# Inverse-root normalisation moved to the Vector engine (diagonal extraction, bit-level seed, TensorE broadcast), and the depthwise convolution split into two accumulators

A Trainium2 kernel in raw Bass, reviewed for correctness before it was run.

## The reference

~~~python
import math
import jax, jax.numpy as jnp
from jax import lax
import numpy as np
D_MODEL = 1024
BATCH = 1
SEQ = 512
DEPTH = 2
EPS = 1e-6
N_EVEN = (DEPTH + 1) // 2
N_ODD = DEPTH // 2
A_WIDTH = D_MODEL // 2
A_GROUPS = 8
CONV_A_WIDTH = 31
B_WIDTH = D_MODEL // 2
B_HEADS = 4
B_HEAD_DIM = B_WIDTH // B_HEADS
CHUNK = 128
EVEN_IN = 2 * A_WIDTH + 2 * B_WIDTH
EVEN_MIX = A_WIDTH + B_WIDTH
C_WIDTH = D_MODEL
CONV_C_WIDTH = 3
ODD_IN = 3 * C_WIDTH
PEER_HEADS = 8
N_KEYS = 128
N_EXPERTS = N_KEYS * N_KEYS
D_KEY = 256
D_KEY_HALF = D_KEY // 2
PEER_TOPK = 16
PEER_CHUNK = 128
kernel_name = "hybrid_conv_gmlp_shortconv_peer_adaln"
def rms_norm(x, g):
    xf = x.astype(jnp.float32)
    y = xf * lax.rsqrt(jnp.mean(xf * xf, axis=-1, keepdims=True) + EPS)
    return (y * g.astype(jnp.float32)).astype(x.dtype)
def layer_norm(x, g, b):
    xf = x.astype(jnp.float32)
    mu = jnp.mean(xf, axis=-1, keepdims=True)
    var = jnp.mean(jnp.square(xf - mu), axis=-1, keepdims=True)
    y = (xf - mu) * lax.rsqrt(var + EPS)
    return (y * g.astype(jnp.float32) + b.astype(jnp.float32)).astype(x.dtype)
def causal_dwconv(x, w):
    k, ch = w.shape
    return lax.conv_general_dilated(
        x, w.astype(x.dtype)[:, None, :], window_strides=(1,), padding=[(k - 1, 0)],
        dimension_numbers=("NWC", "WIO", "NWC"), feature_group_count=ch)
def modulate(h, shift, scale):
    return h * (1.0 + scale[:, None, :]) + shift[:, None, :]
def conv_gmlp_mixer(h, w_in, conv_w, conv_b, cln_g, cln_b, gln_g, gln_b, ws, bs, w_out):
    bsz, seq, _ = h.shape
    z = h @ w_in.astype(h.dtype)
    za, zb = z[..., :2 * A_WIDTH], z[..., 2 * A_WIDTH:]
    a = za[..., :A_WIDTH] * jax.nn.sigmoid(za[..., A_WIDTH:])
    a = causal_dwconv(a, conv_w) + conv_b.astype(h.dtype)
    a = jax.nn.silu(layer_norm(a, cln_g, cln_b))
    zb = jax.nn.gelu(zb, approximate=False)
    u, v = zb[..., :B_WIDTH], zb[..., B_WIDTH:]
    v = layer_norm(v, gln_g, gln_b)
    v = v.reshape(bsz, seq // CHUNK, CHUNK, B_HEADS, B_HEAD_DIM)
    causal = jnp.tril(jnp.ones((CHUNK, CHUNK), dtype=bool))
    ws_m = jnp.where(causal[None], ws, 0.0).astype(h.dtype)
    mixed = jnp.einsum("hts,bnshc->bnthc", ws_m, v) + bs.T.astype(h.dtype)[None, None, :, :, None]
    bout = u * mixed.reshape(bsz, seq, B_WIDTH)
    return jnp.concatenate([a, bout], axis=-1) @ w_out.astype(h.dtype)
def short_conv_mixer(h, w_in, conv_w, w_out):
    z = h @ w_in.astype(h.dtype)
    gb, gc, xin = z[..., :C_WIDTH], z[..., C_WIDTH:2 * C_WIDTH], z[..., 2 * C_WIDTH:]
    y = gb * causal_dwconv(gc * xin, conv_w)
    return y @ w_out.astype(h.dtype)
def peer(h, wq, subkeys, u_tab, v_tab):
    bsz, seq, d = h.shape
    sk = subkeys.astype(jnp.float32)
    def chunk_fn(hc):
        t = hc.shape[0]
        q = (hc @ wq.astype(hc.dtype)).reshape(t, PEER_HEADS, 2, D_KEY_HALF).astype(jnp.float32)
        s = jnp.einsum("thpk,pnk->thpn", q, sk)
        s1, i1 = lax.top_k(s[:, :, 0], PEER_TOPK)
        s2, i2 = lax.top_k(s[:, :, 1], PEER_TOPK)
        cand = (s1[..., :, None] + s2[..., None, :]).reshape(t, PEER_HEADS, PEER_TOPK * PEER_TOPK)
        best, j = lax.top_k(cand, PEER_TOPK)
        e = (jnp.take_along_axis(i1, j // PEER_TOPK, axis=-1) * N_KEYS
             + jnp.take_along_axis(i2, j % PEER_TOPK, axis=-1))
        gate = jax.nn.softmax(best, axis=-1)
        ue = u_tab[e].astype(hc.dtype)
        act = jax.nn.gelu(jnp.einsum("thkd,td->thk", ue, hc).astype(jnp.float32), approximate=False)
        ve = v_tab[e].astype(hc.dtype)
        return jnp.einsum("thk,thkd->td", (gate * act).astype(hc.dtype), ve)
    out = lax.map(chunk_fn, h.reshape(-1, PEER_CHUNK, d))
    return out.reshape(bsz, seq, d)
def setup_inputs(seed: int = 0) -> dict:
    key = jax.random.key(seed)
    ks = jax.random.split(key, 32)
    f32 = jnp.float32
    nrm = lambda k, shape, s: jax.random.normal(k, shape, f32) * s
    D = D_MODEL
    return {
        "x": nrm(ks[0], (BATCH, SEQ, D), 1.0),
        "c": nrm(ks[1], (BATCH, D), 1.0),
        "mod_w": nrm(ks[2], (DEPTH, D, 6 * D), 0.5 * D ** -0.5),
        "mod_b": nrm(ks[3], (DEPTH, 6 * D), 0.02),
        "norm1_g": 1.0 + nrm(ks[4], (DEPTH, D), 0.02),
        "norm2_g": 1.0 + nrm(ks[5], (DEPTH, D), 0.02),
        "ev_w_in": nrm(ks[6], (N_EVEN, D, EVEN_IN), D ** -0.5),
        "ev_conv_w": nrm(ks[7], (N_EVEN, CONV_A_WIDTH, A_WIDTH), CONV_A_WIDTH ** -0.5),
        "ev_conv_b": nrm(ks[8], (N_EVEN, A_WIDTH), 0.02),
        "ev_cln_g": 1.0 + nrm(ks[9], (N_EVEN, A_WIDTH), 0.02),
        "ev_cln_b": nrm(ks[10], (N_EVEN, A_WIDTH), 0.02),
        "ev_gln_g": 1.0 + nrm(ks[11], (N_EVEN, B_WIDTH), 0.02),
        "ev_gln_b": nrm(ks[12], (N_EVEN, B_WIDTH), 0.02),
        "ev_ws": nrm(ks[13], (N_EVEN, B_HEADS, CHUNK, CHUNK), CHUNK ** -0.5),
        "ev_bs": nrm(ks[14], (N_EVEN, B_HEADS, CHUNK), 0.02),
        "ev_w_out": nrm(ks[15], (N_EVEN, EVEN_MIX, D), EVEN_MIX ** -0.5),
        "od_w_in": nrm(ks[16], (N_ODD, D, ODD_IN), D ** -0.5),
        "od_conv_w": nrm(ks[17], (N_ODD, CONV_C_WIDTH, C_WIDTH), CONV_C_WIDTH ** -0.5),
        "od_w_out": nrm(ks[18], (N_ODD, C_WIDTH, D), C_WIDTH ** -0.5),
        "pk_wq": nrm(ks[19], (DEPTH, D, PEER_HEADS * D_KEY), D ** -0.5),
        "pk_subkeys": nrm(ks[20], (DEPTH, 2, N_KEYS, D_KEY_HALF), D_KEY_HALF ** -0.5),
        "pk_u": nrm(ks[21], (DEPTH, N_EXPERTS, D), D ** -0.5),
        "pk_v": nrm(ks[22], (DEPTH, N_EXPERTS, D), 1.0),
        "final_g": 1.0 + nrm(ks[23], (D,), 0.02),
    }
def reference(x, c, mod_w, mod_b, norm1_g, norm2_g, ev_w_in, ev_conv_w, ev_conv_b, ev_cln_g,
              ev_cln_b, ev_gln_g, ev_gln_b, ev_ws, ev_bs, ev_w_out, od_w_in, od_conv_w, od_w_out,
              pk_wq, pk_subkeys, pk_u, pk_v, final_g):
    c_act = jax.nn.silu(c)
    for l in range(DEPTH):
        mod = c_act @ mod_w[l].astype(c.dtype) + mod_b[l].astype(c.dtype)
        sh1, sc1, g1, sh2, sc2, g2 = jnp.split(mod.astype(x.dtype), 6, axis=-1)
        h = modulate(rms_norm(x, norm1_g[l]), sh1, sc1)
        i = l // 2
        if l % 2 == 0:
            y = conv_gmlp_mixer(h, ev_w_in[i], ev_conv_w[i], ev_conv_b[i], ev_cln_g[i], ev_cln_b[i],
                                ev_gln_g[i], ev_gln_b[i], ev_ws[i], ev_bs[i], ev_w_out[i])
        else:
            y = short_conv_mixer(h, od_w_in[i], od_conv_w[i], od_w_out[i])
        x = x + g1[:, None, :] * y
        h = modulate(rms_norm(x, norm2_g[l]), sh2, sc2)
        x = x + g2[:, None, :] * peer(h, pk_wq[l], pk_subkeys[l], pk_u[l], pk_v[l])
    return rms_norm(x, final_g)
_drawn_inputs = setup_inputs
def setup_inputs(seed=0):
    import zlib
    import numpy as np
    out = dict(_drawn_inputs(seed))
    spreads = {}
    factors = {'ev_cln_g': 3.003,
     'ev_cln_b': 3.17,
     'ev_gln_g': 3.475,
     'ev_gln_b': 3.734,
     'ev_bs': 3.338,
     'final_g': 2.901}
    for name, (base, spread) in spreads.items():
        noise = np.random.default_rng([zlib.crc32(name.encode()), seed]).standard_normal(out[name].shape)
        drawn = base * np.exp(spread * noise) if base else spread * noise
        out[name] = __import__('jax').numpy.asarray(drawn.astype(out[name].dtype))
    for name, factor in factors.items():
        out[name] = (out[name] * factor).astype(out[name].dtype)
    return out
~~~

## The kernel before

This version passed the check below.

Parts that the change does not touch are left out, as marked.

~~~python
from contextlib import ExitStack
import numpy as np
import concourse.bass as bass
from concourse import mybir
F32 = mybir.dt.float32
F32R = mybir.dt.float32r
BF16 = mybir.dt.bfloat16
U32 = mybir.dt.uint32
I32 = mybir.dt.int32
ALU = mybir.AluOpType
ACT = mybir.ActivationFunctionType
AX_X = mybir.AxisListType.X
P = 128
D = 1024
KC = D // P
T = 512
EPS = 1e-6
AC = 512 // P
TAPS = 31
HEADS = 8
TOPK = 16
NK = 128
TB = T // P
LOWEST = -3.0e38
MOD = 2 * 6 * KC
MOD_A = 2 * KC
MOD_G = KC
MOD_B = MOD_G + 2 * KC
MOD_C = MOD - MOD_A - MOD_B
MOD_B_RING = 4
MOD_C_ROUNDS = MOD_C // 2
EV_IN, EV_OUT, OD_IN, OD_OUT = 16, KC, 3 * KC, KC
Q_TILES, EXPERT_TILES = 2 * HEADS, NK
BASE = {}
EVAC = {}
# ... lines 36 to 42 left out
TILES = _g
RING = 4
assert all(b % RING == 0 for b in BASE.values()) and MOD_A % RING == 0
TILES_PER_BLOCK = 12
GROUP = 8
HALF = 64
TAIL_TILES = EXPERT_TILES - TB * TILES_PER_BLOCK - T // GROUP
ROWS = [(a, TOPK // (a + 1)) for a in range(TOPK // 2)]
OFFS = np.cumsum([0] + [n for _, n in ROWS]).tolist()
NCAND = OFFS[-1] + TOPK // 2
COLS = {}
# ... lines 54 to 59 left out
NCOLS = _c
def build(nc, stream, mod_rows, x_in, c_in, cols_in, sk_in, ws_in, bs_in, out, act_dram, gate_dram):
    with ExitStack() as ctx:
        def sb(name, shape, dt=F32):
            return ctx.enter_context(nc.sbuf_tensor(name, shape, dt))
        def sem(name):
            return ctx.enter_context(nc.semaphore(name))
        ps = [ctx.enter_context(nc.psum_tensor(f"bank{i}", [P, 512], F32)) for i in range(8)]
# ... lines 68 to 90 left out
        best_e = sb("best_e", [P, HEADS, TOPK])
        expert = sb("expert", [P, HEADS * TOPK], I32)
        expert_i = sb("expert_i", [P, HEADS * TOPK], I32)
        expert_j = sb("expert_j", [P, HEADS * TOPK], I32)
        i_f = sb("i_f", [P, HEADS * TOPK])
        j_f = sb("j_f", [P, HEADS * TOPK])
# ... lines 97 to 101 left out
        gain = sb("gain", [P, 4, KC])
        sk = sb("sk", [P, 2, 2, NK])
        ws = sb("ws", [P, AC, P])
        bs = sb("bs", [P, AC, P])
        ones = sb("ones", [P, P])
        ident = sb("ident", [P, P])
        iota_i = sb("iota_i", [P, P], I32)
        iota_bf = sb("iota_bf", [P, P], BF16)
        iota_f = sb("iota_f", [P, P])
        def part(at, *dims):
            n = int(np.prod(dims))
            v = shared[:, at:at + n]
            if len(dims) == 2:
                return v.rearrange("p (a b) -> p a b", a=dims[0])
            if len(dims) == 3:
                return v.rearrange("p (a b c) -> p a b c", a=dims[0], b=dims[1])
            return v
        sq = part(0, KC, T)
        PAD = TAPS - 1
        z = part(0, 4, T)
        a_pad = part(2048, AC, T + PAD + 2)
        conv = part(4224, AC, T)
        v_c = part(6272, AC, T)
        u_c = part(8320, AC, T)
        v_tok = part(10368, AC, T)
        z_more = part(12416, 4, T)
        ln_sq = [part(12416, AC, T), part(2048, AC, T)]
        ln_bank = [4, 5]
        zc = part(0, 4, T)
        m_pad = part(2048, 2, T + 4)
        y_c = part(4096, KC, T)
        y_slot = part(12416, 2, T)
        q = part(0, Q_TILES, T)
        work = part(0, 2 * HEADS, NK)
        work2 = part(2048, 2 * HEADS, NK)
        pick = part(4096, TOPK, NCAND)
        scores = part(8192, TB, 2 * HEADS, NK)
        gate_st = part(0, 2, NK, HALF)
        g_ring = part(0, RING, T)
        prod = part(2048, 2, T)
        mod_c_ring = part(4096, 2, D)
        mod_b_ring = [oh_j[:].rearrange("p a b c d -> p (a b c d)").bitcast(F32)[:, i * D:(i + 1) * D] for i in range(3)]
        mod_b_ring.append(oh_i[:].rearrange("p a b c -> p (a b c)").bitcast(F32))
        stat = act_ring
        ld = [sem(f"ld{i}") for i in range(RING)]
        act_st = [sem(f"act_st{i}") for i in range(RING)]
        act_ld = [sem(f"act_ld{i}") for i in range(RING)]
        g_ld = [sem(f"g_ld{i}") for i in range(RING)]
        mod_b_ld = [sem(f"mod_b_ld{i}") for i in range(MOD_B_RING)]
        mod_c_ld = [sem(f"mod_c_ld{i}") for i in range(2)]
        g_st = [sem(f"g_st{i}") for i in range(2)]
        names = ("inputs c_in consts mod_a_done mod_b_done mod_c_done c_ready mod_ready hi_ready lo_ready tile_done evac hh_ready hl_ready "
                 "x_ready sq_ready ssum var_ready sd_ready t_ready glu_done act_chain dve_chain pool_chain "
                 "conv_done ln_mm ln_sqd ln_var ln_sd ln_t ln_out v_tr v_tok_ready mixed mixed_read bout "
                 "top_step out_ready stored sc_mm sc_ev topk exp_in exp_out tr_mm tr_read "
                 "oh_ready g_mm g_ev p_ready ph_ready pl_ready z_free").split()
        S = {n: sem(n) for n in names}
        def col(name, i):
            return cols[:, COLS[name] + i:COLS[name] + i + 1]
        def modc(l, which, k):
            i = l * 6 * KC + which * KC + k
            return mod[:, i:i + 1]
        def glu_in(c, which):
            return (z, z_more)[c // 2][:, 2 * (c % 2) + which, :]
        def out_bank(k):
            return ps[(k + 5) % 8][:]
        block = ctx.enter_context(nc.Block())
        @block.sync
        def _(sp):
            sp.dma_start(c_row[:], c_in).then_inc(S["c_in"], 16)
            def load_mod_a(grp, s, wait):
                if wait:
                    sp.wait_ge(S["mod_a_done"], grp * RING + s - RING + 1)
                sp.dma_start(w_raw[:, s, :], mod_rows[grp * RING + s]).then_inc(ld[s], 16)
            for s in range(RING):
                load_mod_a(0, s, False)
            with sp.Fori(1, MOD_A // RING) as i:
                for s in range(RING):
                    load_mod_a(i, s, True)
# ... lines 181 to 184 left out
            for s in range(RING):
                sp.wait_ge(S["mod_a_done"], MOD_A - RING + s + 1)
                sp.dma_start(w_raw[:, s, :], stream[s]).then_inc(ld[s], 16)
            def load_mod_b(m):
                s = m % MOD_B_RING
                if m >= MOD_B_RING:
                    sp.wait_ge(S["mod_b_done"], m - MOD_B_RING + 1)
                sp.dma_start(mod_b_ring[s], mod_rows[MOD_A + m]).then_inc(mod_b_ld[s], 16)
            for m in range(MOD_B_RING):
                load_mod_b(m)
# ... lines 195 to 210 left out
            for l in range(2):
# ... lines 212 to 233 left out
                if l == 0:
                    rounds = MOD_C_ROUNDS
                    for s in range(2):
                        sp.dma_start(mod_c_ring[:, s, :], mod_rows[MOD_A + MOD_B + s]).then_inc(mod_c_ld[s], 16)
                    with sp.Fori(1, rounds) as i:
                        expert_loads(i)
# ... lines 240 to 251 left out
        def _(pool):
            nc.gpsimd.memset(ones[:], 1.0)
            nc.gpsimd.iota(iota_i[:], [[1, P]], base=0, channel_multiplier=0)
            nc.gpsimd.memset(ident[:], 0.0).then_inc(S["pool_chain"], 1)
            pool.wait_ge(S["pool_chain"], 1)
            nc.gpsimd.affine_select(out=ident[:], in_=ident[:], compare_op=ALU.not_equal, fill=1.0, base=0,
                                    pattern=[[-1, P]], channel_multiplier=1)
# ... lines 259 to 267 left out
        def _(act):
            chain = [0]
            def link(ins):
                chain[0] += 1
                ins.then_inc(S["act_chain"], 1)
                act.wait_ge(S["act_chain"], chain[0])
            def make_hi(grp, s, first=False):
                grp, s = grp + s // RING, s % RING
                act.wait_ge(ld[s], (grp + MOD_A // RING) * 16 + 16)
                if not first:
                    act.wait_ge(S["tile_done"], grp * RING + s - 1)
                nc.scalar.activation(w_hi[:, s % 2, :], w_raw[:, s, :], ACT.Copy).then_inc(S["hi_ready"], 1)
            def evacuate(grp, s, dst, func, bank, **kw):
                act.wait_ge(S["tile_done"], grp * RING + s + 1)
                nc.scalar.activation(dst, ps[bank][:], func, **kw).then_inc(S["evac"], 1)
            def step(g, dst, func, **kw):
                evacuate(g // RING, g % RING, dst, func, g % 2, **kw)
                make_hi(g // RING, g % RING + 2)
            def root(done):
                link(nc.scalar.activation(stat[:, 1, :], stat[:, 0, :], ACT.Ln))
                nc.scalar.activation(stat[:, 1, :], stat[:, 1, :], ACT.Exp, scale=-0.5).then_inc(done, 1)
            def square(k):
                nc.scalar.activation(sq[:, k, :], x[:, k, :], ACT.Square).then_inc(S["sq_ready"], 1)
            def norm_act(n, shift):
                if n not in RESIDUAL:
                    for k in range(KC):
                        if n:
                            act.wait_ge(S["x_ready"], XR[n] - KC + k + 1)
                        square(k)
                act.wait_ge(S["var_ready"], n + 1)
                root(S["sd_ready"])
                if shift is None:
                    return
                for k in range(KC):
                    act.wait_ge(S["t_ready"], n * KC + k + 1)
                    nc.scalar.activation(h_hi[:, k, :], sq[:, k, :], ACT.Identity, bias=shift(k)
                                         ).then_inc(S["hh_ready"], 1)
            def ln_squares(m, src):
                act.wait_ge(S["ln_t"], m + 1)
                for c in range(AC):
                    ins = nc.scalar.activation(ln_sq[m][:, c, :], src[:, c, :], ACT.Square)
                ins.then_inc(S["ln_sqd"], 1)
            def ln_root(m):
                act.wait_ge(S["ln_var"], m + 1)
                root(S["ln_sd"])
                act.wait_ge(S["ln_t"], 2 + m + 1)
            def residual_act(name, l):
                base, had = BASE[name], XR[{"ev_out": 0, "od_out": 2}[name]]
                for k in range(KC):
                    step(base + k, y_slot[:, k % 2, :], ACT.Identity, scale=modc(l, 2, k))
                    if k:
                        act.wait_ge(S["x_ready"], had + k)
                        square(k - 1)
                act.wait_ge(S["x_ready"], had + KC)
                square(KC - 1)
            def peer_act(l):
                base = BASE[f"q{l}"]
                for i in range(Q_TILES):
                    step(base + i, q[:, i, :], ACT.Copy)
                for grp in range(TB * 4):
                    act.wait_ge(S["sc_mm"], l * TB * 4 + grp + 1)
                    nc.scalar.copy(scores[:, grp // 4, 4 * (grp % 4):4 * (grp % 4) + 4, :],
                                   ps[2 + grp % 2][:].rearrange("p (a b) -> p a b", a=4)
                                   ).then_inc(S["sc_ev"], 1)
                first = BASE[f"u{l}"] // RING
# ... lines 333 to 341 left out
                def block_steps(b, skip=0):
                    for r in range(skip, per):
                        if r == per - 1:
                            act.wait_ge(S["exp_in"], l * TB + b + 1)
                            nc.scalar.activation(gate[:], best_v[:], ACT.Exp).then_inc(S["exp_out"], 1)
                        for s in range(RING):
                            expert_step(b * per + r, s)
# ... lines 349 to 357 left out
                with act.Fori(0, TB) as b:
                    for half in range(2):
                        act.wait_ge(g_st[half], b * 16 + (l * TB + 1) * 16)
                        with act.Fori(0, HALF // GROUP // RING) as r:
                            for s in range(RING):
                                expert_step(b * 4 + half * 2 + r + at, s)
                                for w in range(2):
                                    act.wait_ge(S["g_mm"], b * 32 + r * 8 + (l * 2 * T // GROUP + half * 16 + 2 * s + w + 1))
                                    nc.scalar.copy(
                                        gate_st[:, half, :, bass.ds(r * (RING * GROUP) + (s * GROUP + 4 * w), 4)]
                                        .rearrange("p j t -> p t j"),
                                        ps[2 + w][:].rearrange("p (t j) -> p t j", t=4)).then_inc(S["g_ev"], 1)
                        act.wait_ge(S["g_ev"], b * 32 + (l * 2 * T // GROUP + half * 16 + 16 + 2))
                        act.dma_start(gate_dram[b * 2 + half], gate_st[:, half, :, :]).then_inc(g_st[half], 16)
# ... lines 372 to 404 left out
            norm_act(0, lambda k: modc(0, 0, k))
            make_hi(0, 0, True)
            make_hi(0, 1, True)
            for c in range(AC):
                step(2 * c, glu_in(c, 0), ACT.Copy)
                step(2 * c + 1, glu_in(c, 1), ACT.Sigmoid)
            for c in range(AC):
                step(8 + c, v_c[:, c, :], ACT.Gelu)
            for c in range(AC):
                step(12 + c, u_c[:, c, :], ACT.Gelu)
            ln_squares(0, v_c)
            ln_squares(1, conv)
            ln_root(0)
            for c in range(AC):
                nc.scalar.activation(v_c[:, c, :], v_c[:, c, :], ACT.Identity, bias=col("gln_b", c)
                                     ).then_inc(S["ln_out"], 1)
            for c in range(AC):
                act.wait_ge(S["v_tr"], c + 1)
                nc.scalar.copy(v_tok[:, c, :], ps[2 + c % 2][:]).then_inc(S["v_tok_ready"], 1)
            ln_root(1)
            for c in range(AC):
                ins = nc.scalar.activation(conv[:, c, :], conv[:, c, :], ACT.Silu, bias=col("cln_b", c))
            link(ins)
            for c in range(AC):
                nc.scalar.activation(h_hi[:, c, :], conv[:, c, :], ACT.Copy).then_inc(S["hh_ready"], 1)
            for c in range(AC):
                act.wait_ge(S["bout"], c + 1)
                nc.scalar.activation(h_hi[:, AC + c, :], u_c[:, c, :], ACT.Copy).then_inc(S["hh_ready"], 1)
            act.wait_ge(S["mod_ready"], 2)
# ... lines 434 to 449 left out
            peer_act(1)
            norm_act(4, None)
        @block.vector
        def _(dve):
            chain = [0]
            def link(ins, plus=0):
                chain[0] += 1
                ins.then_inc(S["dve_chain"], 1)
                dve.wait_ge(S["dve_chain"], plus + chain[0])
            V = nc.vector
            def inverse_root():
                link(V.tensor_tensor(stat[:, 3, :], stat[:, 1, :], stat[:, 1, :], ALU.mult))
                link(V.scalar_tensor_tensor(out=stat[:, 3, :], in0=stat[:, 3, :], scalar=-0.5, in1=stat[:, 0, :],
                                            op0=ALU.mult, op1=ALU.mult))
                link(V.scalar_tensor_tensor(out=stat[:, 2, :], in0=stat[:, 3, :], scalar=1.5, in1=stat[:, 1, :],
                                            op0=ALU.add, op1=ALU.mult))
            def norm_dve(n, gain_col, shift):
                dve.wait_ge(S["ssum"], n + 1)
                V.tensor_scalar(stat[:, 0, :], ps[5][:], 1.0 / D, EPS, ALU.mult, ALU.add).then_inc(S["var_ready"], 1)
                dve.wait_ge(S["sd_ready"], n + 1)
                inverse_root()
                for k in range(KC + 2):
                    if k < KC:
                        V.scalar_tensor_tensor(out=sq[:, k, :], in0=x[:, k, :], scalar=gain_col(k),
                                               in1=stat[:, 2, :], op0=ALU.mult, op1=ALU.mult
                                               ).then_inc(S["t_ready"] if shift else S["out_ready"], 1)
                    if k >= 2 and shift:
                        c = k - 2
                        dve.wait_ge(S["hh_ready"], HR[n] + c + 1)
                        V.scalar_tensor_tensor(out=h_lo[:, c, :], in0=sq[:, c, :], scalar=shift(c),
                                               in1=h_hi[:, c, :].bitcast(F32), op0=ALU.add, op1=ALU.subtract
                                               ).then_inc(S["hl_ready"], 1)
            def ln_centre(m, src):
                dve.wait_ge(S["ln_mm"], m + 1)
                link(V.tensor_scalar(stat[:, m, :], ps[ln_bank[m]][:], 1.0 / (AC * P), None, ALU.mult))
                for c in range(AC):
                    ins = V.tensor_tensor(src[:, c, :], src[:, c, :], stat[:, m, :], ALU.subtract)
                ins.then_inc(S["ln_t"], 1)
            def ln_scale(m, src, gain_name):
                dve.wait_ge(S["ln_t"], 2 + m)
                dve.wait_ge(S["ln_mm"], 2 + m + 1)
                V.tensor_scalar(stat[:, 0, :], ps[ln_bank[m]][:], 1.0 / (AC * P), EPS, ALU.mult, ALU.add
                                ).then_inc(S["ln_var"], 1)
                dve.wait_ge(S["ln_sd"], m + 1)
                inverse_root()
                for c in range(AC):
                    ins = V.scalar_tensor_tensor(out=src[:, c, :], in0=src[:, c, :], scalar=col(gain_name, c),
                                                 in1=stat[:, 2, :], op0=ALU.mult, op1=ALU.mult)
                ins.then_inc(S["ln_t"], 1)
            def mod_row_sum(w, dst):
                return V.scalar_tensor_tensor(out=w, in0=w, scalar=1.0, in1=c_row[:], op0=ALU.mult, op1=ALU.mult,
                                              accum_out=dst)
            def mod_b(m):
                s = m % MOD_B_RING
                dve.wait_ge(mod_b_ld[s], 16 * (m // MOD_B_RING + 1))
                mod_row_sum(mod_b_ring[s], mod[:, MOD_A + m:MOD_A + m + 1]).then_inc(S["mod_b_done"], 1)
            def residual_dve(name):
                for k in range(KC):
# ... lines 508 to 510 left out
                    dve.wait_ge(S["evac"], EVAC[name] + k + 1)
                    V.tensor_tensor(x[:, k, :], x[:, k, :], y_slot[:, k % 2, :], ALU.add).then_inc(S["x_ready"], 1)
            def peer_dve(l):
                LINKS = 20
                base = chain[0]
                with dve.Fori(0, TB) as b:
                    plus = b * LINKS
                    def chained(ins):
                        link(ins, plus)
                    def then_top(ins):
                        link(ins, plus)
                        dve.sem_inc(S["top_step"], 1)
                    dve.wait_ge(S["sc_ev"], b * 4 + (l * TB * 4 + 4))
                    if True:
                        dve.wait_ge(S["sc_ev"], (l + 1) * TB * 4)
                    then_top(V.tensor_copy(work[:], scores[:, bass.ds(b, 1), :, :].rearrange("p o a b -> p (o a) b")))
                    for hp in range(2 * HEADS):
# ... lines 528 to 567 left out
                    for h in range(HEADS):
                        V.tensor_tensor(pick[:], best_f[:, h, :].unsqueeze(2).to_broadcast([P, TOPK, NCAND]),
                                        iota_f[:, 0:NCAND].unsqueeze(1).to_broadcast([P, TOPK, NCAND]),
                                        ALU.is_equal).then_inc(S["topk"], 1)
                        dve.wait_ge(S["topk"], b * 24 + (l * TB * 24 + 3 * h + 1))
                        V.tensor_tensor(pick[:], pick[:], code[:, h, :].unsqueeze(1).to_broadcast([P, TOPK, NCAND]),
                                        ALU.mult).then_inc(S["topk"], 1)
                        dve.wait_ge(S["topk"], b * 24 + (l * TB * 24 + 3 * h + 2))
                        V.tensor_reduce(best_e[:, h, :], pick[:], AX_X, ALU.add).then_inc(S["topk"], 1)
                        dve.wait_ge(S["topk"], b * 24 + (l * TB * 24 + 3 * h + 3))
                    chained(V.tensor_copy(expert[:], best_e[:].rearrange("p h k -> p (h k)")))
                    V.tensor_scalar(expert_i[:], expert[:], 7, None, ALU.logical_shift_right)
                    chained(V.tensor_scalar(expert_j[:], expert[:], NK - 1, None, ALU.bitwise_and))
                    V.tensor_copy(i_f[:], expert_i[:])
                    chained(V.tensor_copy(j_f[:], expert_j[:]))
                    dve.wait_ge(S["exp_out"], b + (l * TB + 1))
                    chained(V.tensor_reduce(gate_z[:], gate[:], AX_X, ALU.add))
                    chained(V.reciprocal(gate_z[:], gate_z[:]))
                    V.tensor_tensor(gate[:], gate[:], gate_z[:].unsqueeze(2).to_broadcast([P, HEADS, TOPK]),
                                    ALU.mult).then_inc(S["tr_read"], 1)
                    dve.wait_ge(S["tr_mm"], b + (l * TB + 1))
                    V.tensor_copy(i_t[:, bass.ds(b * P, P)], ps[4][:, 0:P])
                    V.tensor_copy(j_t[:, bass.ds(b * P, P)], ps[4][:, P:2 * P])
# ... lines 591 to 646 left out
                if l == 0:
                    dve.wait_ge(S["mod_c_done"], MOD_C)
                    add_bias(MOD_A + MOD_B, MOD_C, mod[:, MOD_A + MOD_B:MOD])
                    norm_gain(2)
                    norm_gain(3).then_inc(S["mod_ready"], 1)
# ... lines 652 to 657 left out
                for k in range(KC):
                    ins = V.scalar_tensor_tensor(out=x[:, k, :], in0=out_bank(k), scalar=modc(l, 5, k), in1=x[:, k, :],
                                                 op0=ALU.mult, op1=ALU.add)
                    ins.then_inc(S["x_ready"], 1)
            def add_bias(at, n, src):
                link(V.tensor_tensor(mod[:, at:at + n], src, cols[:, COLS["mod_b"] + at:COLS["mod_b"] + at + n],
                                     ALU.add))
            def norm_gain(n):
                l, which = n // 2, n % 2
                at = l * 6 * KC + (1 + 3 * which) * KC
                name = COLS[("norm1_g", "norm2_g")[which]] + l * KC
                return V.scalar_tensor_tensor(out=gain[:, n, :], in0=mod[:, at:at + KC], scalar=1.0,
                                              in1=cols[:, name:name + KC], op0=ALU.add, op1=ALU.mult)
            dve.wait_ge(S["c_ready"], 1)
            with dve.Fori(0, MOD_A // RING) as i:
                for s in range(RING):
                    dve.wait_ge(ld[s], i * 16 + 16)
                    mod_row_sum(w_raw[:, s, :], mod[:, bass.ds(i * RING + s, 1)]).then_inc(S["mod_a_done"], 1)
            dve.wait_ge(S["mod_a_done"], MOD_A)
            dve.wait_ge(S["consts"], 1)
            V.tensor_copy(iota_bf[:], iota_i[:])
            V.tensor_copy(iota_f[:], iota_i[:])
            add_bias(0, MOD_A, mod[:, 0:MOD_A])
            norm_gain(0).then_inc(S["mod_ready"], 1)
            dve.wait_ge(S["mod_ready"], 1)
            norm_dve(0, lambda k: gain[:, 0, k:k + 1], lambda k: modc(0, 0, k))
            for m in range(MOD_G):
                mod_b(m)
            dve.wait_ge(S["mod_b_done"], MOD_G)
            add_bias(MOD_A, MOD_G, mod[:, MOD_A:MOD_A + MOD_G])
            dve.sem_inc(S["mod_ready"], 1)
            dve.wait_ge(S["hl_ready"], KC)
            link(V.memset(a_pad[:, :, 0:PAD], 0.0))
            def convolve(c):
                dve.wait_ge(S["evac"], 2 * c + 2)
                V.tensor_tensor(a_pad[:, c, PAD:PAD + T], glu_in(c, 0), glu_in(c, 1), ALU.mult
                                ).then_inc(S["glu_done"], 1)
                dve.wait_ge(S["glu_done"], c + 1)
                link(V.tensor_scalar(conv[:, c, :], a_pad[:, c, 0:T], col("conv_w", c * TAPS), col("conv_b", c),
                                     ALU.mult, ALU.add))
                for tap in range(1, TAPS):
                    ins = V.scalar_tensor_tensor(out=conv[:, c, :], in0=a_pad[:, c, tap:tap + T],
                                                 scalar=col("conv_w", c * TAPS + tap), in1=conv[:, c, :],
                                                 op0=ALU.mult, op1=ALU.add)
                    if tap < TAPS - 1:
                        link(ins)
                ins.then_inc(S["conv_done"], 1)
            for c in range(AC):
                convolve(c)
            ln_centre(0, v_c)
            dve.wait_ge(S["conv_done"], AC)
            ln_centre(1, conv)
            ln_scale(0, v_c, "gln_g")
            ln_scale(1, conv, "cln_g")
            for c in range(AC):
                dve.wait_ge(S["mixed"], c + 1)
                V.tensor_tensor(z[:, c % 2, :].rearrange("p (n t) -> p n t", t=P),
                                ps[6 + c % 2][:].rearrange("p (n t) -> p n t", t=P),
                                bs[:, c:c + 1, :].to_broadcast([P, T // P, P]), ALU.add).then_inc(S["mixed_read"], 1)
                dve.wait_ge(S["mixed_read"], c + 1)
                V.tensor_tensor(u_c[:, c, :], u_c[:, c, :], z[:, c % 2, :], ALU.mult).then_inc(S["bout"], 1)
            for c in range(KC):
                dve.wait_ge(S["hh_ready"], KC + c + 1)
                src = conv[:, c, :] if c < AC else u_c[:, c - AC, :]
                V.tensor_tensor(h_lo[:, c, :], src, h_hi[:, c, :].bitcast(F32), ALU.subtract
                                ).then_inc(S["hl_ready"], 1)
            residual_dve("ev_out")
            dve.wait_ge(S["mod_b_done"], MOD_B)
            add_bias(MOD_A + MOD_G, MOD_B - MOD_G, mod[:, MOD_A + MOD_G:MOD_A + MOD_B])
            norm_gain(1).then_inc(S["mod_ready"], 1)
            dve.wait_ge(S["mod_ready"], 3)
# ... lines 729 to 733 left out
            for c in range(KC):
# ... lines 735 to 738 left out
                for k in (1, 2):
                    link(V.scalar_tensor_tensor(out=y_c[:, c, :], in0=m_pad[:, m, k:k + T],
                                                scalar=col("od_conv_w", 3 * c + k), in1=y_c[:, c, :],
                                                op0=ALU.mult, op1=ALU.add))
                V.tensor_tensor(y_c[:, c, :], y_c[:, c, :], zc[:, 2, :], ALU.mult).then_inc(S["z_free"], 1)
            dve.wait_ge(S["z_free"], KC)
            for c in range(KC):
# ... lines 746 to 753 left out
        def _(pe):
            MM = nc.tensor.matmul
            def operands_ready(grp, s):
                pe.wait_ge(S["hi_ready"], grp * RING + s + 1)
                pe.wait_ge(S["lo_ready"], grp * RING + s + 1)
            def project(grp, s, banked, operand=None):
                operands_ready(grp, s)
                if banked is not None:
                    pe.wait_ge(S["evac"], banked - 1)
                o = ps[s % 2][:]
                for k in range(KC):
# ... lines 765 to 770 left out
                    if operand is not None:
                        pe.wait_ge(S["hl_ready"], operand * KC + k + 1)
                    ins = MM(o, hi, h_lo[:, k, :], start=False, stop=(k == KC - 1))
                ins.then_inc(S["tile_done"], 1)
            def projections(name, n, operand):
                g, b = BASE[name] // RING, EVAC[name]
                for s in range(RING):
                    project(g, s, None if b + s < 2 else b + s, operand if s == 0 else None)
                with pe.Fori(1, n // RING) as i:
                    for s in range(RING):
                        project(i + g, s, i * RING + (b + s))
            def projections_and_squares(name, operand, n):
                g, b = BASE[name] // RING, EVAC[name]
                for k in range(KC + 2):
                    if k < KC:
                        project(g + k // RING, k % RING, b + k, operand if k == 0 else None)
                    if k >= 2:
                        square_sum(n, k - 2)
            def square_sum(n, k):
                pe.wait_ge(S["sq_ready"], n * KC + k + 1)
                ins = MM(ps[5][:], ones[:], sq[:, k, :], start=(k == 0), stop=(k == KC - 1))
                if k == KC - 1:
                    ins.then_inc(S["ssum"], 1)
            def sum_squares(n):
                for k in range(KC):
                    square_sum(n, k)
            def ln_sum(m, src):
                for c in range(AC):
                    ins = MM(ps[ln_bank[m]][:], ones[:], src[:, c, :], start=(c == 0), stop=(c == AC - 1))
                ins.then_inc(S["ln_mm"], 1)
            def peer_pe(l):
                projections(f"q{l}", Q_TILES, 2 + 3 * l)
                pe.wait_ge(S["evac"], EVAC[f"u{l}"])
                for grp in range(TB * 4):
                    b = grp // 4
                    if grp >= 2:
                        pe.wait_ge(S["sc_ev"], l * TB * 4 + grp - 1)
                    for w in range(4):
                        hp = 4 * (grp % 4) + w
                        ins = MM(ps[2 + grp % 2][:, w * NK:(w + 1) * NK], q[:, hp, b * P:(b + 1) * P],
                                 sk[:, l, hp % 2, :], start=True, stop=True)
                    ins.then_inc(S["sc_mm"], 1)
                first, banked = BASE[f"u{l}"] // RING, EVAC[f"u{l}"]
                per = TILES_PER_BLOCK // RING
                with pe.Fori(0, TB) as b:
                    with pe.Fori(0, per) as r:
                        for s in range(RING):
                            project(b * per + r + first, s, b * TILES_PER_BLOCK + r * RING + (banked + s))
                    pe.wait_ge(S["tr_read"], b + (l * TB + 1))
                    nc.tensor.transpose(ps[4][:, 0:P], i_f[:], ident[:])
                    nc.tensor.transpose(ps[4][:, P:2 * P], j_f[:], ident[:])
# ... lines 822 to 846 left out
                def accumulate(grp, s, start, stop):
# ... lines 848 to 850 left out
                    for k in range(KC):
# ... lines 852 to 855 left out
                        MM(out_bank(k), hi, h_hi[:, s % 2, :], start=start, stop=False)
                        MM(out_bank(k), hi, h_lo[:, s % 2, :], start=False, stop=False)
                        ins = MM(out_bank(k), lo, h_hi[:, s % 2, :], start=False, stop=stop)
                    ins.then_inc(S["tile_done"], 1)
                last = EXPERT_TILES // RING - 1
                for s in range(RING):
                    accumulate(0, s, s == 0, False)
                with pe.Fori(1, last) as i:
                    for s in range(RING):
                        accumulate(i, s, False, False)
# ... lines 866 to 869 left out
            sum_squares(0)
            projections("ev_in", EV_IN, 0)
            pe.wait_ge(S["evac"], EV_IN)
            ln_sum(0, v_c)
            pe.wait_ge(S["conv_done"], AC)
            ln_sum(1, conv)
            for m in range(2):
                pe.wait_ge(S["ln_sqd"], m + 1)
                ln_sum(m, ln_sq[m])
            for c in range(AC):
                pe.wait_ge(S["ln_out"], c + 1)
                if c >= 2:
                    pe.wait_ge(S["v_tok_ready"], c - 1)
                for n in range(T // P):
                    ins = nc.tensor.transpose(ps[2 + c % 2][:, n * P:(n + 1) * P], v_c[:, c, n * P:(n + 1) * P],
                                              ident[:])
                ins.then_inc(S["v_tr"], 1)
            for c in range(AC):
                pe.wait_ge(S["v_tok_ready"], c + 1)
                if c >= 2:
                    pe.wait_ge(S["mixed_read"], c - 1)
                for n in range(T // P):
                    ins = MM(ps[6 + c % 2][:, n * P:(n + 1) * P], v_tok[:, c, n * P:(n + 1) * P], ws[:, c, :],
                             start=True, stop=True)
                ins.then_inc(S["mixed"], 1)
            projections_and_squares("ev_out", 1, 1)
            peer_pe(0)
            sum_squares(2)
            projections("od_in", OD_IN, 3)
            projections_and_squares("od_out", 4, 3)
            peer_pe(1)
            sum_squares(4)
N_INPUTS = 5
RESIDUAL = (1, 3)
XR = [0, KC, 2 * KC, 3 * KC, 4 * KC]
HR = [0, 2 * KC, 3 * KC, 5 * KC, 6 * KC]
def kernel(**inputs):
    import concourse.bacc as bacc
    from concourse.bass_utils import run_bass_kernel_spmd
    a = {n: np.asarray(v) for n, v in inputs.items()}
    def tiles(w, order=None):
        t = w.reshape(KC, P, -1, P).transpose(2, 1, 0, 3)
        return t if order is None else t[order]
    ev_order = [i for c in range(AC) for i in (c, AC + c)] + [3 * AC + c for c in range(AC)] \
        + [2 * AC + c for c in range(AC)]
# ... lines 915 to 951 left out
    args = {n: nc.dram_tensor(n, v.shape, mybir.dt.from_np(v.dtype), kind="ExternalInput").ap()
            for n, v in arrays.items()}
    out = nc.dram_tensor("out", [P, KC, T], F32, kind="ExternalOutput").ap()
    act_dram = nc.dram_tensor("act_dram", [EXPERT_TILES, P, T], F32).ap()
    gate_dram = nc.dram_tensor("gate_dram", [T // HALF, P, NK, HALF], F32).ap()
# ... lines 957 to 961 left out
~~~

## The change

The five RMS norms and two layer norms stop taking their inverse root from ScalarE's Ln and Exp. VectorE picks each token's sum off the diagonal of the broadcast PSUM bank into a `[P, TB]` tile, takes an integer-shift seed and three Newton steps there, then writes a diagonal matrix that TensorE spreads back over all partitions with a matmul against `ones`. The first norm's root is also computed before the last group of modulation rows. The 31-tap convolution keeps even and odd taps in separate sums, so that successive VectorE instructions do not wait on each other.

~~~diff
--- before.py
+++ after.py
@@ -107,8 +107,11 @@
         ident = sb("ident", [P, P])
         iota_i = sb("iota_i", [P, P], I32)
         iota_bf = sb("iota_bf", [P, P], BF16)
         iota_f = sb("iota_f", [P, P])
+        var_c = sb("var_c", [P, TB])
+        root_c = sb("root_c", [P, TB])
+        root_t = sb("root_t", [P, TB])
         def part(at, *dims):
             n = int(np.prod(dims))
             v = shared[:, at:at + n]
             if len(dims) == 2:
@@ -120,8 +123,9 @@
         PAD = TAPS - 1
         z = part(0, 4, T)
         a_pad = part(2048, AC, T + PAD + 2)
         conv = part(4224, AC, T)
+        odd_taps = part(10368, 1, T)
         v_c = part(6272, AC, T)
         u_c = part(8320, AC, T)
         v_tok = part(10368, AC, T)
         z_more = part(12416, 4, T)
@@ -150,10 +154,10 @@
         mod_b_ld = [sem(f"mod_b_ld{i}") for i in range(MOD_B_RING)]
         mod_c_ld = [sem(f"mod_c_ld{i}") for i in range(2)]
         g_st = [sem(f"g_st{i}") for i in range(2)]
         names = ("inputs c_in consts mod_a_done mod_b_done mod_c_done c_ready mod_ready hi_ready lo_ready tile_done evac hh_ready hl_ready "
-                 "x_ready sq_ready ssum var_ready sd_ready t_ready glu_done act_chain dve_chain pool_chain "
-                 "conv_done ln_mm ln_sqd ln_var ln_sd ln_t ln_out v_tr v_tok_ready mixed mixed_read bout "
+                 "x_ready sq_ready ssum diag_ready inv_ready t_ready glu_done act_chain dve_chain pool_chain "
+                 "tap conv_done ln_mm ln_sqd ln_t ln_out v_tr v_tok_ready mixed mixed_read bout "
                  "top_step out_ready stored sc_mm sc_ev topk exp_in exp_out tr_mm tr_read "
                  "oh_ready g_mm g_ev p_ready ph_ready pl_ready z_free").split()
         S = {n: sem(n) for n in names}
         def col(name, i):
@@ -282,21 +286,16 @@
                 nc.scalar.activation(dst, ps[bank][:], func, **kw).then_inc(S["evac"], 1)
             def step(g, dst, func, **kw):
                 evacuate(g // RING, g % RING, dst, func, g % 2, **kw)
                 make_hi(g // RING, g % RING + 2)
-            def root(done):
-                link(nc.scalar.activation(stat[:, 1, :], stat[:, 0, :], ACT.Ln))
-                nc.scalar.activation(stat[:, 1, :], stat[:, 1, :], ACT.Exp, scale=-0.5).then_inc(done, 1)
             def square(k):
                 nc.scalar.activation(sq[:, k, :], x[:, k, :], ACT.Square).then_inc(S["sq_ready"], 1)
             def norm_act(n, shift):
                 if n not in RESIDUAL:
                     for k in range(KC):
                         if n:
                             act.wait_ge(S["x_ready"], XR[n] - KC + k + 1)
                         square(k)
-                act.wait_ge(S["var_ready"], n + 1)
-                root(S["sd_ready"])
                 if shift is None:
                     return
                 for k in range(KC):
                     act.wait_ge(S["t_ready"], n * KC + k + 1)
@@ -306,12 +305,8 @@
                 act.wait_ge(S["ln_t"], m + 1)
                 for c in range(AC):
                     ins = nc.scalar.activation(ln_sq[m][:, c, :], src[:, c, :], ACT.Square)
                 ins.then_inc(S["ln_sqd"], 1)
-            def ln_root(m):
-                act.wait_ge(S["ln_var"], m + 1)
-                root(S["ln_sd"])
-                act.wait_ge(S["ln_t"], 2 + m + 1)
             def residual_act(name, l):
                 base, had = BASE[name], XR[{"ev_out": 0, "od_out": 2}[name]]
                 for k in range(KC):
                     step(base + k, y_slot[:, k % 2, :], ACT.Identity, scale=modc(l, 2, k))
@@ -413,16 +408,16 @@
             for c in range(AC):
                 step(12 + c, u_c[:, c, :], ACT.Gelu)
             ln_squares(0, v_c)
             ln_squares(1, conv)
-            ln_root(0)
+            act.wait_ge(S["ln_t"], 3)
             for c in range(AC):
                 nc.scalar.activation(v_c[:, c, :], v_c[:, c, :], ACT.Identity, bias=col("gln_b", c)
                                      ).then_inc(S["ln_out"], 1)
             for c in range(AC):
                 act.wait_ge(S["v_tr"], c + 1)
                 nc.scalar.copy(v_tok[:, c, :], ps[2 + c % 2][:]).then_inc(S["v_tok_ready"], 1)
-            ln_root(1)
+            act.wait_ge(S["ln_t"], 4)
             for c in range(AC):
                 ins = nc.scalar.activation(conv[:, c, :], conv[:, c, :], ACT.Silu, bias=col("cln_b", c))
             link(ins)
             for c in range(AC):
@@ -456,23 +451,39 @@
                 chain[0] += 1
                 ins.then_inc(S["dve_chain"], 1)
                 dve.wait_ge(S["dve_chain"], plus + chain[0])
             V = nc.vector
-            def inverse_root():
-                link(V.tensor_tensor(stat[:, 3, :], stat[:, 1, :], stat[:, 1, :], ALU.mult))
-                link(V.scalar_tensor_tensor(out=stat[:, 3, :], in0=stat[:, 3, :], scalar=-0.5, in1=stat[:, 0, :],
-                                            op0=ALU.mult, op1=ALU.mult))
-                link(V.scalar_tensor_tensor(out=stat[:, 2, :], in0=stat[:, 3, :], scalar=1.5, in1=stat[:, 1, :],
-                                            op0=ALU.add, op1=ALU.mult))
+            def inverse_root(done, bank, width):
+                for b in range(TB):
+                    ins = V.scalar_tensor_tensor(out=stat[:, 1, b * P:(b + 1) * P], in0=ps[bank][:, b * P:(b + 1) * P],
+                                                 scalar=1.0 / width, in1=ident[:], op0=ALU.mult, op1=ALU.mult,
+                                                 accum_out=var_c[:, b:b + 1])
+                link(ins)
+                link(V.tensor_scalar(var_c[:], var_c[:], EPS, None, ALU.add))
+                link(V.tensor_scalar(root_c[:].bitcast(I32), var_c[:].bitcast(I32), 1, None,
+                                     ALU.logical_shift_right))
+                link(V.tensor_scalar(root_c[:].bitcast(I32), root_c[:].bitcast(I32), -1.0, float(0x5F3759DF),
+                                     ALU.mult, ALU.add))
+                for _ in range(3):
+                    link(V.tensor_tensor(root_t[:], root_c[:], root_c[:], ALU.mult))
+                    link(V.scalar_tensor_tensor(out=root_t[:], in0=root_t[:], scalar=-0.5, in1=var_c[:],
+                                                op0=ALU.mult, op1=ALU.mult))
+                    link(V.scalar_tensor_tensor(out=root_c[:], in0=root_t[:], scalar=1.5, in1=root_c[:],
+                                                op0=ALU.add, op1=ALU.mult))
+                for b in range(TB):
+                    ins = V.tensor_scalar(stat[:, 0, b * P:(b + 1) * P], ident[:], root_c[:, b:b + 1], None, ALU.mult)
+                ins.then_inc(S["diag_ready"], 1)
+                dve.wait_ge(S["inv_ready"], done + 1)
+            def norm_root(n):
+                dve.wait_ge(S["ssum"], n + 1)
+                inverse_root(ROOTS_BEFORE[n], 5, D)
             def norm_dve(n, gain_col, shift):
-                dve.wait_ge(S["ssum"], n + 1)
-                V.tensor_scalar(stat[:, 0, :], ps[5][:], 1.0 / D, EPS, ALU.mult, ALU.add).then_inc(S["var_ready"], 1)
-                dve.wait_ge(S["sd_ready"], n + 1)
-                inverse_root()
+                if n:
+                    norm_root(n)
                 for k in range(KC + 2):
                     if k < KC:
                         V.scalar_tensor_tensor(out=sq[:, k, :], in0=x[:, k, :], scalar=gain_col(k),
-                                               in1=stat[:, 2, :], op0=ALU.mult, op1=ALU.mult
+                                               in1=ps[5][:], op0=ALU.mult, op1=ALU.mult
                                                ).then_inc(S["t_ready"] if shift else S["out_ready"], 1)
                     if k >= 2 and shift:
                         c = k - 2
                         dve.wait_ge(S["hh_ready"], HR[n] + c + 1)
@@ -487,15 +498,12 @@
                 ins.then_inc(S["ln_t"], 1)
             def ln_scale(m, src, gain_name):
                 dve.wait_ge(S["ln_t"], 2 + m)
                 dve.wait_ge(S["ln_mm"], 2 + m + 1)
-                V.tensor_scalar(stat[:, 0, :], ps[ln_bank[m]][:], 1.0 / (AC * P), EPS, ALU.mult, ALU.add
-                                ).then_inc(S["ln_var"], 1)
-                dve.wait_ge(S["ln_sd"], m + 1)
-                inverse_root()
+                inverse_root(ROOTS_BEFORE[1] - 2 + m, ln_bank[m], AC * P)
                 for c in range(AC):
                     ins = V.scalar_tensor_tensor(out=src[:, c, :], in0=src[:, c, :], scalar=col(gain_name, c),
-                                                 in1=stat[:, 2, :], op0=ALU.mult, op1=ALU.mult)
+                                                 in1=ps[ln_bank[m]][:], op0=ALU.mult, op1=ALU.mult)
                 ins.then_inc(S["ln_t"], 1)
             def mod_row_sum(w, dst):
                 return V.scalar_tensor_tensor(out=w, in0=w, scalar=1.0, in1=c_row[:], op0=ALU.mult, op1=ALU.mult,
                                               accum_out=dst)
@@ -668,16 +676,20 @@
                 name = COLS[("norm1_g", "norm2_g")[which]] + l * KC
                 return V.scalar_tensor_tensor(out=gain[:, n, :], in0=mod[:, at:at + KC], scalar=1.0,
                                               in1=cols[:, name:name + KC], op0=ALU.add, op1=ALU.mult)
             dve.wait_ge(S["c_ready"], 1)
-            with dve.Fori(0, MOD_A // RING) as i:
+            def mod_a(i):
                 for s in range(RING):
                     dve.wait_ge(ld[s], i * 16 + 16)
                     mod_row_sum(w_raw[:, s, :], mod[:, bass.ds(i * RING + s, 1)]).then_inc(S["mod_a_done"], 1)
-            dve.wait_ge(S["mod_a_done"], MOD_A)
+            with dve.Fori(0, MOD_A // RING - 1) as i:
+                mod_a(i)
             dve.wait_ge(S["consts"], 1)
             V.tensor_copy(iota_bf[:], iota_i[:])
             V.tensor_copy(iota_f[:], iota_i[:])
+            norm_root(0)
+            mod_a(MOD_A // RING - 1)
+            dve.wait_ge(S["mod_a_done"], MOD_A)
             add_bias(0, MOD_A, mod[:, 0:MOD_A])
             norm_gain(0).then_inc(S["mod_ready"], 1)
             dve.wait_ge(S["mod_ready"], 1)
             norm_dve(0, lambda k: gain[:, 0, k:k + 1], lambda k: modc(0, 0, k))
@@ -692,17 +704,21 @@
                 dve.wait_ge(S["evac"], 2 * c + 2)
                 V.tensor_tensor(a_pad[:, c, PAD:PAD + T], glu_in(c, 0), glu_in(c, 1), ALU.mult
                                 ).then_inc(S["glu_done"], 1)
                 dve.wait_ge(S["glu_done"], c + 1)
-                link(V.tensor_scalar(conv[:, c, :], a_pad[:, c, 0:T], col("conv_w", c * TAPS), col("conv_b", c),
-                                     ALU.mult, ALU.add))
-                for tap in range(1, TAPS):
-                    ins = V.scalar_tensor_tensor(out=conv[:, c, :], in0=a_pad[:, c, tap:tap + T],
-                                                 scalar=col("conv_w", c * TAPS + tap), in1=conv[:, c, :],
-                                                 op0=ALU.mult, op1=ALU.add)
-                    if tap < TAPS - 1:
-                        link(ins)
-                ins.then_inc(S["conv_done"], 1)
+                sums = (conv[:, c, :], odd_taps[:, 0, :])
+                V.tensor_scalar(sums[0], a_pad[:, c, 0:T], col("conv_w", c * TAPS), col("conv_b", c),
+                                ALU.mult, ALU.add).then_inc(S["tap"], 1)
+                V.tensor_scalar(sums[1], a_pad[:, c, 1:1 + T], col("conv_w", c * TAPS + 1), None,
+                                ALU.mult).then_inc(S["tap"], 1)
+                for tap in range(2, TAPS):
+                    dve.wait_ge(S["tap"], c * TAPS + tap - 1)
+                    V.scalar_tensor_tensor(out=sums[tap % 2], in0=a_pad[:, c, tap:tap + T],
+                                           scalar=col("conv_w", c * TAPS + tap), in1=sums[tap % 2],
+                                           op0=ALU.mult, op1=ALU.add).then_inc(S["tap"], 1)
+                dve.wait_ge(S["tap"], (c + 1) * TAPS)
+                V.tensor_tensor(sums[0], sums[0], sums[1], ALU.add).then_inc(S["conv_done"], 1)
+                dve.wait_ge(S["conv_done"], c + 1)
             for c in range(AC):
                 convolve(c)
             ln_centre(0, v_c)
             dve.wait_ge(S["conv_done"], AC)
@@ -790,8 +806,15 @@
                 pe.wait_ge(S["sq_ready"], n * KC + k + 1)
                 ins = MM(ps[5][:], ones[:], sq[:, k, :], start=(k == 0), stop=(k == KC - 1))
                 if k == KC - 1:
                     ins.then_inc(S["ssum"], 1)
+                    spread_roots(ROOTS_BEFORE[n], 5)
+            def spread_roots(done, bank):
+                pe.wait_ge(S["diag_ready"], done + 1)
+                for b in range(TB):
+                    ins = MM(ps[bank][:, b * P:(b + 1) * P], ones[:], stat[:, 0, b * P:(b + 1) * P],
+                             start=True, stop=True)
+                ins.then_inc(S["inv_ready"], 1)
             def sum_squares(n):
                 for k in range(KC):
                     square_sum(n, k)
             def ln_sum(m, src):
@@ -875,8 +898,10 @@
             ln_sum(1, conv)
             for m in range(2):
                 pe.wait_ge(S["ln_sqd"], m + 1)
                 ln_sum(m, ln_sq[m])
+            for m in range(2):
+                spread_roots(ROOTS_BEFORE[1] - 2 + m, ln_bank[m])
             for c in range(AC):
                 pe.wait_ge(S["ln_out"], c + 1)
                 if c >= 2:
                     pe.wait_ge(S["v_tok_ready"], c - 1)
@@ -899,8 +924,9 @@
             projections_and_squares("od_out", 4, 3)
             peer_pe(1)
             sum_squares(4)
 N_INPUTS = 5
+ROOTS_BEFORE = (0, 3, 4, 5, 6)
 RESIDUAL = (1, 3)
 XR = [0, KC, 2 * KC, 3 * KC, 4 * KC]
 HR = [0, 2 * KC, 3 * KC, 5 * KC, 6 * KC]
 def kernel(**inputs):
~~~

## The check

The check is the build for the chip, then a run in the instruction-level simulator with its race detector on. The run must end, and the outputs must be finite and agree with the reference within bounds. The ways it can end:

A. it passes
B. a data race: two accesses to the same memory (SBUF, PSUM or DRAM) that nothing orders, a PSUM bank conflict among them
C. a semaphore race: a wait that different increments can meet, or an increment or clear that is not ordered with a wait and can change what the wait sees
D. deadlock or hang: instructions wait on each other for ever, whether the build finds the cycle, the simulator stops, or the run times out
E. NaN or inf turns up in an output or on the way
F. wrong values: finite, but they differ from the reference by more than the check allows
G. a read of memory that was never written or still holds another tile's data, or an access out of bounds
H. the build refuses the kernel: no space, an operand or instruction that the hardware rules do not allow, or a check of the builder such as low-precision accumulation
I. the chip stops the program with an error

## The review, before the run

**Root handshake.** There are seven roots, indexed 0 (norm 0), 1 and 2 (the layer norms), and 3 to 6 (norms 1 to 4). `ROOTS_BEFORE = (0, 3, 4, 5, 6)` and `ROOTS_BEFORE[1] - 2 + m` give exactly these on both engines. Each root adds one to `diag_ready` (DVE) and one to `inv_ready` (PE), and each side waits for `done + 1`. PE runs them in DVE's order. For the layer norms, both square sums (`ln_mm` 3 and 4) precede both spreads, so `ln_scale(0)` and `ln_scale(1)` can each start. There is no cycle.

**Norm 0 reorder.** DVE now waits on `ssum` before the last `mod_a` group.
- SP's loop loads groups 1 to 3. Its last wait is 3·4+3−4+1 = 12 on `mod_a_done`, which `Fori(0, 3)` supplies.
- The waits for 13 to 16 guard only the `stream` loads. The omitted lines should hold the input DMAs. If x were loaded behind those waits, this would deadlock.
- An ACT wait on `mod_ready` before the norm-0 squares would also deadlock, but none is needed, because `t_ready` covers the bias.

**PSUM banks 4 and 5.** Banks 4 and 5 now stay live through the scaling reads.
- The sums are read before `diag_ready`, so the spread overwrites finished data.
- The next writers of bank 5 are `ln_sum(1, conv)` (behind `conv_done`), `square_sum` (behind `x_ready` and `sq_ready`), and `accumulate` (behind `hl_ready` and the expert chain). All follow DVE's reads.
- Bank 4 is next written by the router transposes, much later. Projections use banks 0 and 1.
- Four `start=True` matmuls in one bank overwrite disjoint columns, and nothing accumulates across them.

**`stat`.** The layer-norm means sit in `stat[:, 0]` and `stat[:, 1]`. `ln_scale(0)` waits `ln_t` ≥ 2, so both subtractions have finished. `stat[:, 0]` is rewritten only after `inv_ready` proves PE has read it. ACT's later use as `act_ring` follows `t_ready`.

**`var_c`, `root_c`, `root_t`.** Every dependent step goes through `link`. The four `accum_out` writes are covered by the link on the last one, because the engine is in order.

**`ident`.** DVE reads it after `consts`. The increment is in omitted lines after the `affine_select`. The old `add_bias` read of `cols` also relied on `consts`, so it should come late enough.

**ACT.** `ln_t` reaches 3 and 4 after the two scales, which matches the new waits.

**Convolution.** Tap j is increment c·31+j+1. Tap j waits for c·31+j−1, which is tap j−2, the last writer of its accumulator. The final add waits (c+1)·31, and `conv_done` ≥ c+1 protects `odd_taps` before the next channel block. `odd_taps` covers columns 10368 to 10880. `u_c` ends at 10368, and `v_tok` is first written after `ln_t` ≥ 3 and `v_tr`. No live data is hit.

**Numerics.** `ps[p, b·128+p]` is the right token on its own partition. The integer seed is computed in fp32, because VectorE converts integers and is exact only below 2^24 (the Trainium skill, "VectorE: DVE Perf Modes"). Values near 10^9 lose at most about 128 counts, negligible against a 2^23 mantissa. The result stays below 2^31. An error of about 3e-2 goes to 2e-3, then 5e-6, then fp32 rounding. Multiplying the diagonal by fp32 ones changes no token's value materially, and the off-diagonal products are finite zeros.

**Build rules.** Each DVE instruction has at most one PSUM tensor input, which the Trainium skill requires ("PSUM — Partial Sum Buffer"). The shift repeats the form used for `expert_i`. The semaphore total falls by one. SBUF grows by three 16-byte rows per partition. `bass.ds` with a plain integer start is ordinary.

**Least trusted place.** The norm-0 reorder deserves the least trust, because its safety rests on where the inputs are loaded and on `consts` covering `ident`. The visible waits are consistent with both: stopping the loop one group early is just what lets SP leave its own loop.

Chances: A 0.85, B 0.04, C 0.01, D 0.04, E 0.01, F 0.02, G 0.01, H 0.02, I 0.00.

Forecast: A

## The result

The version passed the check.

## Which parts matter

Each of these was run through the same check:

- the change without its part at lines 676 to 704 (from `dve.wait_ge(S["mod_a_done"], MOD_A)`) of the kernel before: deadlocked ("DeadlockException: Deadlock detected! / simulate(): machine quiescent with 33 timeline(s) still parked — deadlock: /   core 0 I-10246: parked on SemWait { wait: SyncWait { sync_type: semaphore, id: 127, ant_name: Some("mod_a_done"), wait_mode: sem_ge_reg, wait_value: None, wait_reg: Some("SP_tmp_64") }, receive_overhead_ns: 0 }")

## Why

**What the left-out run decides.** That run dropped the part at lines 676 to 704 but, as the diff reads, kept the separate edit that turns `with dve.Fori(0, MOD_A // RING) as i:` into `def mod_a(i):`. The function is then defined and never called.
- The waiter stands on SP, in `with sp.Fori(1, MOD_A // RING) as i:`, at `sp.wait_ge(S["mod_a_done"], grp * RING + s - RING + 1)`. In the lines shown it is the only SP wait on `mod_a_done` with a register value, which fits the printed `wait_reg: Some("SP_tmp_64")`.
- The holder is DVE. After `c_ready` it has no `mod_row_sum` to issue and goes straight to `dve.wait_ge(S["mod_a_done"], MOD_A)`, waiting for its own missing increments.

So SP waits for DVE. The tool prints one of 33 parked timelines; DVE's place is from the code. The run shows that the calls in this part are needed. It does not test the early root or the split convolution separately.

**Norm 0 reorder.** `with dve.Fori(0, MOD_A // RING - 1) as i:` makes three trips of four, so `mod_a_done` is 12 when DVE stops in `norm_root(0)` for `ssum`. SP's last loop wait is 3·4+3−4+1 = 12, so SP leaves its loop. Waits 13 to 16 stand ahead of the `stream` loads and of all that SP issues after those. The pass shows that the squares can finish without them. One trip fewer would leave 8 against SP's next wait of 9. If x is loaded after that loop, DVE and SP would then hang (not run; the loads are in lines left out).

**Root numbering.** Root r raises `diag_ready` to r+1, then `inv_ready` to r+1. `ROOTS_BEFORE = (0, 3, 4, 5, 6)` counts the two layer-norm roots between norms 0 and 1. Had norm 1 used index 1, both waits would already be met, and DVE could read bank 5 before the spread (not run).

**PSUM reuse.** Bank 5 now serves as the scale operand until the last `in1=ps[5][:]`. After norm 0, its next writer is `ln_sum(1, conv)`, behind `pe.wait_ge(S["conv_done"], AC)`, which DVE signals after those reads. After norm 1, the next writer in the lines shown is `out_bank(0)`, which is also bank 5, behind the normalised operands and the expert chain.

**The spread.** With `ones` stationary, each output column is the sum of one column of the diagonal, which is one root plus zeros. For that root to be the right token's, the sum bank must hold on partition p the sum of token b·128+p in column b·128+p, and the earlier `ones` matmul puts every token's sum on every partition.

**Convolution.** Tap j is increment c·31+j+1 and depends on tap j−2, increment c·31+j−1. `dve.wait_ge(S["tap"], c * TAPS + tap - 1)` is exactly that. One less would leave the read of the accumulator unordered. `dve.wait_ge(S["conv_done"], c + 1)` keeps the next block off `odd_taps`. `v_tok` shares its columns but is written only after `ln_t` reaches 3.

**Seed.** `float(0x5F3759DF)` lies above 2^30, where fp32 steps by 128. An error of that size is about 1.5e-5 of a mantissa. Three Newton steps take a 3.4e-2 error to about 2e-3, 5e-6 and then fp32 rounding.

**Not settled.** No run isolates the seed, the spread or the convolution, and no timing is shown, so any gain in speed is open.

## On a chip

The pass does not show how the chip converts the fp32 seed on its int32 write or how exactly its fp32 matmul returns a root times one; for both, nothing is shown. The waits between dependent VectorE instructions should carry over, since the Trainium skill ("VectorE: DVE Perf Modes") says the drain between two such instructions does not make a read after a write safe and a semaphore does.

## The review in hindsight

The forecast of A was right. The deciding step was the count on the reorder: "Its last wait is 3·4+3−4+1 = 12 on `mod_a_done`, which `Fori(0, 3)` supplies." It set the shortened DVE loop against SP's waits with numbers, and it named the input loads in the left-out lines as the remaining risk. The pass settles that risk for the simulator.

The convolution was also closed by counting, with tap j−2 as the last writer of its own accumulator.

One argument was thin. That `consts` covers `ident` was supported partly by "The old `add_bias` read of `cols` also relied on `consts`". An old read of another buffer does not prove when `ident` is finished. The lines that would show it are left out, and the review listed the point among its least trusted.

## What to carry to other kernels

When a step that waits on a new event is moved ahead of part of a loop, count how far the shortened loop takes each semaphore and compare that with the last wait the other engine must pass to produce the event. When sequential accumulation is split in two, recompute each wait as the increment number of the last writer of that same accumulator, and check the reuse of the extra buffer. When a loop body becomes a function, check that every former trip is still called: the run with the calls left out ended in a deadlock on the semaphore the body raises.
